# Second-matmul phase of the first two superblocks: a fourth hybrid product, with new placement of staging, scratch and partial-sum buffers

A Trainium2 kernel in Tile, reviewed for correctness before it was run.

## The reference

~~~python
import numpy as np
from scipy.special import erf
def setup_inputs():
    batch, m, k, h, n = 16, 512, 768, 3072, 768
    return {
        "x": np.random.randn(batch, m, k).astype(np.float32),
        "w1": np.random.randn(k, h).astype(np.float32),
        "b1": np.random.randn(h).astype(np.float32),
        "w2": np.random.randn(h, n).astype(np.float32),
    }
def reference(x: np.ndarray, w1: np.ndarray, b1: np.ndarray,
              w2: np.ndarray) -> np.ndarray:
    y = np.matmul(x, w1) + b1
    y = 0.5 * y * (1.0 + erf(y / np.sqrt(2.0)))
    return np.matmul(y, w2).astype(np.float32)
import numpy as _np_drawn
_drawn = setup_inputs
def setup_inputs():
    _np_drawn.random.seed(137043012)
    return _drawn()
~~~

## The kernel before

This version passed the check below.

Parts that the change does not touch are left out, as marked.

~~~python
from contextlib import ExitStack
import concourse.bass as bass
import concourse.tile as tile
from concourse import bass_utils, mybir
from concourse._compat import with_exitstack
from concourse.masks import make_identity
FP32 = mybir.dt.float32
F16 = mybir.dt.float16
P = 128
ADD = mybir.AluOpType.add
SUB = mybir.AluOpType.subtract
GELU = mybir.ActivationFunctionType.Gelu
PSUM = bass.MemoryType.PSUM
B11, B21, T1, B22, T3, T2, T4 = range(7)
RAW = {B11: (0, 0), T1: (0, 1), B21: (1, 0), B22: (1, 1)}
@with_exitstack
def kernel_body(
    ctx: ExitStack,
    tc: tile.TileContext,
    x: bass.AP,
    w1: bass.AP,
    b1: bass.AP,
    w2: bass.AP,
    out: bass.AP,
):
    nc = tc.nc
    B, M, K = x.shape
    H = w1.shape[1]
    N = w2.shape[1]
    R = B * M
    SB = 1024
    RH = SB // 2
    nsb = R // SB
    KQ = K // P // 2
    NH = H // P // 2
    N2 = N // 2
    NU = RH // P
# ... lines 38 to 41 left out
    NQ = NH // 2
    N4 = N2 // 2
    FQ = 2 * N4
    wp = ctx.enter_context(tc.tile_pool(name="wp", bufs=1))
    pp = ctx.enter_context(tc.tile_pool(name="pp", bufs=1, space=PSUM))
    dp = ctx.enter_context(tc.tile_pool(name="dp", bufs=1, space=bass.MemoryType.DRAM))
    w1s = [dp.tile([P, 7 * KQ * P], F16, name=f"w1s{n}") for n in range(NH)]
    w2s = {(p, q): dp.tile([P, NQ, N4], F16, name=f"w2s{p}{q}")
           for p in range(1, 8) for q in range(1, 8)}
    ONE = 2
    WB = NQ * N4
    SBUFS = NH * RH
    LB = NQ * 2 * P
    RING = 10
    PAR = 2 * RH * N2 // P
    GR = 4 * NH * RH
    XT_N, XS_N = 4 * KQ * RH, 3 * KQ * RH
    WT_N = 7 * KQ * P
    W2_N = 2 * NH * N4
    GS_N = NH * P
# ... lines 62 to 73 left out
    arena = wp.tile([P, max(o_w2 + 4 * W2_N, o_par + 4 * PAR)], F16, name="arena")
    def cut(off, n, pattern=None, **dims):
        ap = arena[:, off:off + n]
        return ap.rearrange(pattern, **dims) if pattern else ap
    def halves(off):
        return [cut(off + h * (GR // 2), GR // 2, "p (c a r) -> p c a r", c=NH, a=2)
                for h in range(2)]
    Gs = [halves(0), halves(GR)]
    def g_of(sb):
        return Gs[min(sb, 1)]
    def xt_at(off):
        return cut(off, XT_N, "p (a c r) -> p a c r", a=2, c=2 * KQ)
    def xs_at(off):
        return [cut(off + k * (XS_N // 3), XS_N // 3, "p (c r) -> p c r", c=KQ)
                for k in range(3)]
    XTs = {0: xt_at(o_x0), 1: xt_at(o_x1)}
    XSs = {0: xs_at(o_x0 + XT_N), 1: xs_at(o_x1 + XT_N)}
    for sb in range(2, nsb):
        XTs[sb] = xt_at(sb % 2 * XT_N)
        XSs[sb] = xs_at(2 * XT_N)
    def wt_at(off):
        return cut(off, WT_N)
    def w1_raw(wt):
        return wt[:, 0:4 * KQ * P].rearrange("p (k c) -> p k c", c=2 * P)
    def w1_op(wt, slot):
# ... lines 99 to 101 left out
        return wt[:, slot * KQ * P:(slot + 1) * KQ * P].rearrange("p (k c) -> p k c", c=P)
    o_wt2 = 2 * XT_N + XS_N
    wt_own = [wt_at(o_wt + k * WT_N) for k in range(3)]
    W2P = 2 * W2_N
    o_far = [o_w2 + W2P, o_w2 + W2P + WT_N, o_w2 + W2P + 2 * WT_N, o_w2 + W2P - WT_N]
    slots = dict(enumerate([wt_at(o_wt + k * WT_N) for k in range(3)] + [wt_at(o) for o in o_far]))
    slots.update({7: slots[0], 8: slots[1], 9: slots[2], 10: slots[3], 11: slots[4]})
    wt_late = [wt_at(o_wt2), wt_at(o_wt2 + WT_N)] + wt_own[:2]
    wt_far = [wt_at(o_lev + 8 * RH + k * WT_N) for k in range(3)]
    assert 8 * RH + 3 * WT_N <= 8 * LB
    xh_late = [cut(o_wt2 + 2 * WT_N + k * K, K) for k in range(3)]
    pws = [cut(o_pw + k * 1024, 1024).bitcast(FP32) for k in range(3)]
    ring = [cut(o_ring + k * WB, WB, "p (c n) -> p c n", c=NQ) for k in range(RING)]
    GA, GB = [cut(o_sum + k * SBUFS, SBUFS, "p (c r) -> p c r", c=NH) for k in range(2)]
    lev = [[cut(o_lev + (4 * b + k) * LB, LB, "p (c r) -> p c r", c=NQ) for k in range(4)]
           for b in range(2)]
    lev0 = [cut(o_par + PAR + k * LB, LB, "p (c r) -> p c r", c=NQ) for k in range(4)]
    par = [cut(o_par + k * PAR, PAR).bitcast(FP32).rearrange(
        "p (r t h n) -> p r t h n", r=2, t=2, h=2) for k in range(4)]
    def tmp_at(off):
        return cut(off, 4 * RH).bitcast(FP32).rearrange("p (a r) -> p a r", a=2)
    tmps = [tmp_at(o_par + 3 * k * PAR) for k in range(2)]
    tmps0 = [tmp_at(o_lev + 4 * k * RH) for k in range(2)]
    tmps1 = [tmp_at(o_tmp + 4 * k * RH) for k in range(2)]
    o_stage = o_wt + 2 * WT_N
    stage = [cut(o_stage + k * WB, WB, "p (c n) -> p c n", c=NQ)
             for k in range((o_x0 - o_stage) // WB)]
    w2rows = [cut(o_w2 + k * W2P, W2P, "p (c n) -> p c n", c=NH) for k in range(2)]
    w2v = {}
    for k, pair in enumerate(((B11, T3), (B21, B22))):
        for m, slot in enumerate(pair):
            w2v[slot] = w2rows[k][:, :, m * N2:(m + 1) * N2].rearrange("p c (h n) -> p h c n", h=2)
    for slot, off in ((T2, o_x0), (T1, o_x0 + W2_N + 2 * GS_N), (T4, o_x1 + XT_N)):
        w2v[slot] = cut(off, W2_N, "p (h c n) -> p h c n", h=2, c=NH)
    GS = [cut(o, GS_N, "p (c r) -> p c r", c=NH)
          for o in (o_x0 + W2_N, o_x0 + W2_N + GS_N, o_x1, o_x1 + GS_N)]
    osbs = [cut(o, PAR).bitcast(FP32).rearrange("p (a n) -> p a n", a=2)
            for o in (o_wt, o_x1 + 2 * GS_N)]
    par1, par4 = [cut(o, PAR).bitcast(FP32).rearrange("p (r t h n) -> p r t h n", r=2, t=2, h=2)
                  for o in (o_wt, o_x1 + 2 * GS_N)]
    par11 = cut(o_w2, W2P).bitcast(FP32).rearrange("p (c n) -> p c n", c=NH)[:, 0:8, 0:N4].rearrange(
        "p (r t h) n -> p r t h n", r=2, t=2)
    osbs1 = [cut(XT_N + k * PAR, PAR).bitcast(FP32).rearrange("p (a n) -> p a n", a=2)
             for k in range(2)]
    def lev_strip(c, r):
        return [Gs[0][k // 2][:, c:c + NQ, k % 2, r:r + 2 * P] for k in range(4)]
    b1t = wp.tile([P, 2 * NH], FP32, name="b1t")
    ident = wp.tile([P, P], F16, name="ident")
    bX = [pp.tile([P, 512], FP32, name=f"bX{k}") for k in range(2)]
    bY = [pp.tile([P, 512], FP32, name=f"bY{k}") for k in range(2)]
    bZ = pp.tile([P, 512], FP32, name="bZ")
    bW = pp.tile([P, 512], FP32, name="bW")
    bT = [pp.tile([P, 2 * KQ, P], F16, name=f"bT{k}") for k in range(2)]
    with tc.manual_schedule():
        soon, queue, late, slow = [], [], [], []
        def tt(o, a, b, op):
            nc.vector.tensor_tensor(out=o, in0=a, in1=b, op=op)
        def later(n, f, q=None):
            (queue if q is None else q).append((70 + n * 0.52, f))
        def sums(ns):
            for q in (soon, queue):
                while q and ns >= q[0][0] * 0.6:
                    ns -= q[0][0]
                    q.pop(0)[1]()
        def flush(q):
            while q:
                q.pop(0)[1]()
        wts = {}
        def hi_of(n):
            sb, k = divmod(n, NH)
            return k if sb < ONE else k // 2 + NQ * (k % 2)
        def load_wt(n):
            hi = hi_of(n)
            if n >= NH:
                sb, k = divmod(n, NH)
                wts[n] = wt_far[k - 4] if 4 <= k < 7 else wt_late[(sb + 2 + k - 7 * (k > 6)) % 4]
                nc.sync.dma_start(out=wts[n], in_=w1s[hi][:])
                return
            wts[n] = slots[n]
            nc.gpsimd.dma_start(out=w1_raw(wts[n]), in_=w1r[:, :, 2 * hi * P:2 * (hi + 1) * P])
        def keep(n):
            nc.sync.dma_start(out=w1s[hi_of(n)][:], in_=wts[n])
        def prep_wt(n, ks=()):
            o = {s: w1_op(wts[n], s) for s in range(7)}
            early = ((T3, B22, T1, SUB), (T2, T3, B11, ADD), (T4, B21, T2, SUB), (T1, T1, B11, SUB))
            usual = ((T3, B22, T1, SUB), (T1, T1, B11, SUB), (T2, B22, T1, SUB), (T4, B21, T2, SUB))
            for d, a, b, op in [early[k] for k in ks] if ks else usual:
                later(KQ * P, lambda d=d, a=a, b=b, op=op: tt(o[d], o[a], o[b], op), soon)
        def load_w2(k, c0, c1):
            nc.gpsimd.dma_start(out=w2rows[k][:, c0:c1, :], in_=w2r[:, k, c0:c1, :])
        W2C = 3
        def prep_w2(d, c, q):
            a, b = {T1: (T3, B11), T2: (B22, T1), T3: (B22, T3), T4: (B21, T2)}[d]
            o = [w2v[s][:, :, c:c + W2C, :] for s in (d, a, b)]
            later(2 * W2C * N4, lambda: tt(*o, SUB), q)
        SLOT = {1: B11, 2: B21, 3: B22, 4: T4, 5: T1, 6: T2, 7: T3}
        staged = [0]
        puts, raws = [], []
        def quarters(p):
            w = w2v[SLOT[p]]
            return w[:, 0, 0:NQ, :], w[:, 1, 0:NQ, :], w[:, 0, NQ:NH, :], w[:, 1, NQ:NH, :]
        def split_w2(p, t=None, q=None):
            b11, b12, b21, b22 = quarters(p)
            def put(q, src):
                nc.sync.dma_start(out=w2s[p, q][:], in_=src)
            if t is None:
                t = {n: stage[(staged[0] + k) % len(stage)] for k, n in enumerate((7, 5, 6, 4))}
                staged[0] += 4
            for n, a, b in ((7, b22, b12), (5, b12, b11), (6, b22, t[5]), (4, b21, t[6])):
                def f(n=n, a=a, b=b):
                    tt(t[n], a, b, SUB)
                    puts.append(lambda: put(n, t[n]))
                later(WB, f, slow if q is None else q)
            return t
        def raw_w2(p):
            b11, _, b21, b22 = quarters(p)
            for n, b in ((1, b11), (2, b21), (3, b22)):
                raws.append(lambda p=p, n=n, b=b: nc.sync.dma_start(out=w2s[p, n][:], in_=b))
        ORDER = (1, 6, 2, 7, 5, 4, 3)
        w2_order = [(ORDER[0], q) for q in (1, 2, 5, 6)]
        for i in range(1, 8):
            for d, q in ((0, 1), (1, 7), (0, 5), (1, 3), (0, 6), (1, 4), (0, 2)):
                if 0 <= i - d < 7:
                    w2_order.append((ORDER[i - d], q))
        w2_at = {pq: n for n, pq in enumerate(w2_order)}
        def ring_of(sb, n):
            return ring[((sb - ONE) * 49 + n) % RING]
        def load_ring(sb, n):
            if n < 49 and sb < nsb:
                nc.sync.dma_start(out=ring_of(sb, n), in_=w2s[w2_order[n]][:])
        xhs = {}
        def xh_of(sb, t):
            if sb < ONE:
                return cut(sb * GR + GR // 2 + t * K, K)
            return xh_late[t % 3]
        def load_x(sb, t):
            xhs[t] = xh_of(sb, t)
            nc.gpsimd.dma_start(out=xhs[t], in_=xr[:, sb * 8 + t, :])
        def xT_of(sb, t):
            return XTs[sb][:, t // NU, :, (t % NU) * P:(t % NU + 1) * P]
        def transpose_dma(sb, t):
            nc.sync.dma_start_transpose(out=xT_of(sb, t), in_=xhs[t])
        def copy_halves(out, in_):
            for c in (slice(0, KQ), slice(KQ, 2 * KQ)):
                nc.scalar.copy(out=out[:, c, :], in_=in_[:, c, :])
        def transpose_pe(sb, t, copy=nc.scalar.copy):
            for kc in range(2 * KQ):
                nc.tensor.transpose(out=bT[t % 2][:, kc, :], in_=xhs[t][:, kc * P:(kc + 1) * P],
                                    identity=ident[:])
            copy(out=xT_of(sb, t), in_=bT[t % 2][:])
        def blocks(sb):
            XT = XTs[sb]
            return [XT[:, a, c:c + KQ, :] for a in range(2) for c in (0, KQ)]
        def x_sums(sb, q, r=slice(0, RH), ks=range(4)):
            A11, A12, A21, A22 = [a[:, :, r] for a in blocks(sb)]
            S1, S2, S4 = [a[:, :, r] for a in XSs[sb]]
            n = KQ * len(range(RH)[r])
            ops = ((S1, A21, A22, ADD), (S2, S1, A11, SUB), (A21, A11, A21, SUB), (S4, A12, S2, SUB))
            for k in ks:
                later(n, lambda k=k: tt(*ops[k]), q)
        def g_sum(k, U, c0=0, c1=NH, q=None):
            G1, G2 = g_of(U // NU)
            r = slice(U % NU * P, (U % NU + 1) * P)
            g11, g21 = G1[:, c0:c1, 0, r], G1[:, c0:c1, 1, r]
            g12, g22 = G2[:, c0:c1, 0, r], G2[:, c0:c1, 1, r]
            s = [t[:, c0:c1, :] for t in GS]
            a, b, op = ((g21, g22, ADD), (s[0], g11, SUB), (g11, g21, SUB), (g12, s[1], SUB))[k]
            later((c1 - c0) * P, lambda: tt(s[k], a, b, op), q)
        G1, G2 = Gs[1]
        OPERAND = {1: G1[:, :, 0, :], 2: G2[:, :, 0, :], 3: GB, 4: G2[:, :, 1, :],
                   5: GA, 6: GB, 7: G1[:, :, 1, :]}
        def half_sums(c, ks=(0, 1, 2)):
            g11, g21, g22 = G1[:, c, 0, :], G1[:, c, 1, :], G2[:, c, 1, :]
            n = len(range(NH)[c]) * RH
            for k in ks:
                o, a, b, op = ((GA[:, c, :], g21, g22, ADD), (GB[:, c, :], GA[:, c, :], g11, SUB),
                               (g21, g11, g21, SUB))[k]
                later(n, lambda o=o, a=a, b=b, op=op: tt(o, a, b, op))
        def s4_sum(r, h):
            c, rr = slice(h * NQ, (h + 1) * NQ), slice(r * 2 * P, (r + 1) * 2 * P)
            later(NQ * 2 * P, lambda: tt(GB[:, c, rr], G2[:, c, 0, rr], GB[:, c, rr], SUB))
        def lev_of(i):
            return lev[(i - 1) % 2] if i else lev0
        def lev_sums(i, c0=0, c1=NQ, ks=(0, 1, 2, 3), q=None, p=None, levs=None):
            A = OPERAND[ORDER[i] if p is None else p]
            a11, a12 = A[:, c0:c1, 0:2 * P], A[:, NQ + c0:NQ + c1, 0:2 * P]
            a21, a22 = A[:, c0:c1, 2 * P:RH], A[:, NQ + c0:NQ + c1, 2 * P:RH]
            s = [t[:, c0:c1, :] for t in (lev_of(i) if levs is None else levs)]
            for k in ks:
                a, b, op = ((a21, a22, ADD), (s[0], a11, SUB), (a11, a21, SUB),
                            (a12, s[1], SUB))[k]
                later((c1 - c0) * 2 * P, lambda k=k, a=a, b=b, op=op: tt(s[k], a, b, op), q)
        class Unit1:
            F = RH
            C = KQ
            def __init__(self, g, sb, k):
                self.g, self.sb, self.k = g, sb, k
                self.hi = hi_of(sb * NH + k)
                self.wt = wts[k if sb < ONE else sb * NH + k]
                self.G = g_of(sb)
                self.XS = XSs[sb]
            def mm(self, p, dst, first, c0, c1):
                A11, A12, A21, A22 = blocks(self.sb)
                a, slot = {1: (A11, B11), 2: (A12, B21), 3: (self.XS[2], B22), 4: (A22, T4),
                           5: (self.XS[0], T1), 6: (self.XS[1], T2), 7: (A21, T3)}[p]
                for c in range(c0, c1):
                    nc.tensor.matmul(out=dst[:, 0:RH], lhsT=w1_op(self.wt, slot)[:, c, :],
                                     rhs=a[:, c, :], start=first and c == 0,
                                     stop=c == self.C - 1, skip_group_check=True)
            def alloc(self):
                self.tmp = (tmps1 if self.sb < ONE else
                            tmps0 if self.sb > ONE and self.k < 4 else tmps)[self.g % 2]
            def c12(self):
                return self.tmp[:, 0, :]
            def c22(self):
                return self.tmp[:, 1, :]
            def right_done(self):
                hi = self.hi
                nc.scalar.activation(out=self.G[1][:, hi, :, :], in_=self.tmp, func=GELU,
                                     bias=b1t[:, 2 * hi + 1:2 * hi + 2])
            def left_done(self, row, bank):
                hi = self.hi
                nc.scalar.activation(out=self.G[0][:, hi, row, :], in_=bank[:, 0:RH], func=GELU,
                                     bias=b1t[:, 2 * hi:2 * hi + 1])
        class Unit2:
            F = N2
            C = NH
            def __init__(self, g, sb, u):
                self.g, self.sb, self.u = g, sb, u
                self.lean = sb > 0
                self.o = (osbs1 if self.lean else osbs)[u % 2]
            def mm(self, p, dst, first, c0, c1):
                if self.lean and p in (1, 2, 4):
                    return
                r = slice(self.u * P, (self.u + 1) * P)
                G1, G2 = g_of(self.sb)
                w = w2v[SLOT[p]]
                for c in range(c0, c1):
                    a = {1: G1[:, c, 0, r], 2: G2[:, c, 0, r], 4: G2[:, c, 1, r],
                         3: GS[3][:, c, :], 5: GS[0][:, c, :], 6: GS[1][:, c, :],
                         7: GS[2][:, c, :]}[p]
                    nc.tensor.matmul(out=dst[:, 0:N2], lhsT=a, rhs=w[:, :, c, :],
                                     start=first and c == 0, stop=c == self.C - 1,
                                     skip_group_check=True)
            def alloc(self):
                pass
            def rows(self, o):
                return o[:, self.u // 2, self.u % 2].rearrange("p h n -> p (h n)")
            def c12(self):
                return self.o[:, 0, N2:N]
            def c22(self):
                return self.o[:, 1, N2:N]
            def right_done(self):
                c0 = N2 if self.lean else 0
                nc.sync.dma_start(out=orr[:, self.sb * 8 + self.u, c0:N], in_=self.o[:, 0, c0:N])
            def left_done(self, row, bank):
                if self.lean and row == 0:
                    return
                if self.lean:
                    tt(self.o[:, 1, 0:N2], bank[:, 0:N2], self.rows(par4), ADD)
                else:
                    nc.scalar.copy(out=self.o[:, row, 0:N2], in_=bank[:, 0:N2])
                if row == 1:
                    nc.sync.dma_start(out=orr[:, self.sb * 8 + NU + self.u, :],
                                      in_=self.o[:, 1, :])
        units3 = {}
        class Unit3:
            F = FQ
            C = 2 * NQ
            def __init__(self, g, sb, i):
                self.g, self.sb, self.i = g, sb, i
                self.p = ORDER[i]
                units3[self.p] = self
                add, dst = {1: (None, 0), 6: (0, 1), 2: (0, 0), 7: (1, 2), 5: (None, 3),
                            3: (1, 1), 4: (2, 0)}[self.p]
                self.add = None if add is None else par[add]
                self.dst = par[dst]
                self.alloc = lambda: None
            def mm(self, q, dst, first, c0, c1, ts=(0, 1)):
                A = OPERAND[self.p]
# ... lines 382 to 384 left out
                for c in range(NQ):
                    for t in ts:
                        r = slice(t * P, (t + 1) * P)
                        rr = slice((2 + t) * P, (3 + t) * P)
                        a = {1: A[:, c, r], 2: A[:, NQ + c, r], 4: A[:, NQ + c, rr],
                             3: s[3][:, c, r], 5: s[0][:, c, r], 6: s[1][:, c, r],
                             7: s[2][:, c, r]}[q]
                        nc.tensor.matmul(out=dst[:, t * N4:(t + 1) * N4], lhsT=a,
                                         rhs=w[:, c, :],
                                         start=first and c == 0 and t == ts[0],
# ... lines 395 to 402 left out
            def quarter(self, o, r, h):
                return o[:, r, :, h, :]
            def bank(self, b):
                return b[:, 0:FQ].rearrange("p (t n) -> p t n", t=2)
            def c12(self):
# ... lines 408 to 412 left out
            def store(self, r):
# ... lines 414 to 416 left out
                eng.dma_start(out=orr[:, s0:s0 + 2, right * N2:(right + 1) * N2],
                              in_=self.dst[:, r].rearrange("p t h n -> p t (h n)"))
            def store_quarter(self, r, h):
                s0 = self.sb * 8 + 2 * r
                c0 = N2 + h * N4
                nc.sync.dma_start(out=orr[:, s0:s0 + 2, c0:c0 + N4], in_=self.dst[:, r, :, h, :])
            @property
            def ends(self):
                return self.sb + 1 == nsb and self.p == ORDER[-1]
            def left_done(self, row, bank):
                o = self.quarter(self.dst, row, 0)
                if self.add is None:
                    nc.scalar.copy(out=o, in_=self.bank(bank))
                else:
                    nc.vector.tensor_tensor(out=o, in0=self.bank(bank),
                                            in1=self.quarter(self.add, row, 0), op=ADD)
                if row == 1:
                    self.finish()
            def finish(self):
                if not self.ends and self.p in (2, 3, 4):
                    self.store(0)
                    self.store(1)
                if self.p == 5:
                    for r in range(2):
                        later(2 * N2, lambda r=r: tt(par[1][:, r], par[1][:, r], par[3][:, r],
                                                     ADD), soon)
            def c22_sum(self, r):
                tt(par[3][:, r], par[2][:, r], par[3][:, r], ADD)
                self.store(r)
        class UnitH(Unit3):
            def __init__(self, g, sb, m):
                self.g, self.sb, self.p = g, sb, HYBRID[m]
                self.lev, self.w = hyb_lev[m], dict(hyb_w[self.p])
                b11, _, b21, b22 = quarters(self.p)
                self.w.update({1: b11, 2: b21, 3: b22})
                self.add = par1 if self.p == 2 else None
                self.dst = {1: par1, 4: par4, 2: par11}[self.p]
                self.alloc = lambda: None
            def mm(self, q, dst, first, c0, c1):
                A, s = OPERAND[self.p], self.lev
                for c in range(NQ):
                    for t in range(2):
                        r = slice(t * P, (t + 1) * P)
                        rr = slice((2 + t) * P, (3 + t) * P)
                        a = {1: A[:, c, r], 2: A[:, NQ + c, r], 4: A[:, NQ + c, rr],
                             3: s[3][:, c, r], 5: s[0][:, c, r], 6: s[1][:, c, r],
                             7: s[2][:, c, r]}[q]
                        nc.tensor.matmul(out=dst[:, t * N4:(t + 1) * N4], lhsT=a,
                                         rhs=self.w[q][:, c, :],
                                         start=first and c == 0 and t == 0,
                                         stop=c == NQ - 1, skip_group_check=True)
            def finish(self):
                if self.p == 2:
                    for n in range(NU):
                        nc.gpsimd.dma_start(
                            out=orr[:, self.sb * 8 + n, 0:N2].rearrange("p (h n) -> p h n", h=2),
                            in_=self.dst[:, n // 2, n % 2])
        HYBRID = (1, 4, 2)
        hyb_lev = [lev_strip(0, 0), lev_strip(NQ, 0), lev_strip(0, 2 * P)]
        hyb_w = {}
        def wb_at(off):
            return cut(off, WB, "p (c n) -> p c n", c=NQ)
        def p1(u, c0, c1):
            u.mm(1, bX[u.g % 2], True, c0, c1)
        def copy_xy(u):
            if isinstance(u, Unit2) and u.lean:
                nc.scalar.copy(out=bY[u.g % 2][:, 0:u.F], in_=u.rows(par1))
                return
            nc.scalar.copy(out=bY[u.g % 2][:, 0:u.F], in_=bX[u.g % 2][:, 0:u.F])
        def add_c22(u):
            w = u.pw[0]
            if isinstance(u, Unit3):
                nc.vector.tensor_tensor(out=u.c22(), in0=u.bank(bY[u.g % 2]), in1=u.bank(w), op=ADD)
            else:
                nc.vector.tensor_tensor(out=u.c22(), in0=bY[u.g % 2][:, 0:u.F],
                                        in1=w[:, 0:u.F], op=ADD)
        def p7(u):
            u.mm(7, bY[u.g % 2], False, 0, u.C)
            add_c22(u)
            if isinstance(u, Unit3) and u.ends:
                u.store_quarter(1, 1)
                u.left_done(1, bY[u.g % 2])
        def p5(u):
            u.mm(5, bW, True, 0, u.C)
            w = pws[u.g % 2]
            nc.scalar.copy(out=w[:, 0:u.F], in_=bW[:, 0:u.F])
            u.pw = [w, w]
            if isinstance(u, Unit3) and u.add is not None:
                u.pw[0] = pws[2]
                nc.vector.tensor_tensor(out=u.bank(u.pw[0]), in0=u.bank(bW),
                                        in1=u.quarter(u.add, 1, 1), op=ADD)
        def p3(u):
            u.mm(3, bZ, False, 0, u.C)
            w = u.pw[1]
            if isinstance(u, Unit3):
                nc.vector.tensor_tensor(out=u.c12(), in0=u.bank(bZ), in1=u.bank(w), op=ADD)
                if u.ends:
                    u.store(0)
            else:
                nc.vector.tensor_tensor(out=u.c12(), in0=bZ[:, 0:u.F], in1=w[:, 0:u.F], op=ADD)
        def p4(u):
            if isinstance(u, Unit3) and u.ends:
                u.last(bX)
                return
            u.mm(4, bY[u.g % 2], False, 0, u.C)
            u.left_done(1, bY[u.g % 2])
        def p6(u):
            u.mm(6, bY[u.g % 2], False, 0, u.C)
            on_act = isinstance(u, Unit3) or (isinstance(u, Unit2) and u.lean) or (isinstance(u, Unit1) and u.sb >= ONE and u.g % 2)
            if isinstance(u, Unit3) and u.add is not None:
                nc.vector.tensor_tensor(out=u.bank(bZ), in0=u.bank(bY[u.g % 2]),
                                        in1=u.quarter(u.add, 0, 1), op=ADD)
            elif on_act:
                nc.scalar.copy(out=bZ[:, 0:u.F], in_=bY[u.g % 2][:, 0:u.F])
            else:
                nc.vector.tensor_copy(out=bZ[:, 0:u.F], in_=bY[u.g % 2][:, 0:u.F])
        def p2(u):
            u.mm(2, bX[u.g % 2], False, 0, u.C)
            u.alloc()
            u.left_done(0, bX[u.g % 2])
        def period(i, j, fill):
            if isinstance(j, Unit1) and isinstance(i, Unit3):
                p1(i, 0, i.C)
                copy_xy(i)
# ... lines 541 to 619 left out
        banks = {(0, 0): (bX[0], bY[0]), (1, 0): (bX[1], bY[1]),
                 (0, 1): (bW, bZ), (1, 1): (bX[1], bY[1])}
        def plain(n, row, side, half, r=slice(0, RH)):
            slot = ((B11, T1), (B21, B22))[half][side]
            for c in range(KQ):
                nc.tensor.matmul(out=banks[n, row][side][:, r], lhsT=w1_op(wts[n], slot)[:, c, :],
                                 rhs=blocks(0)[2 * row + half][:, c, r],
                                 start=half == 0 and c == 0 and r.start == 0,
                                 stop=half == 1 and c == KQ - 1, skip_group_check=True)
        def plain_done(n, row, side):
            nc.scalar.activation(out=Gs[0][side][:, n, row, :], in_=banks[n, row][side][:, 0:RH],
                                 func=GELU, bias=b1t[:, 2 * n + side:2 * n + side + 1])
# ... lines 632 to 701 left out
        KEEP = {at[1, 0]: range(7), at[0, 7] + 1: (7,), at[0, 8]: (8,), at[0, 9]: (9,), at[0, 10]: (10,), at[0, 11]: (11,)}
# ... lines 703 to 749 left out
        def fill_mm1(sb, k, slot):
# ... lines 751 to 772 left out
            if slot == 5:
                for m in {0: (3, 4), 1: (5, 6, 7), 2: (8,), 3: (9,), 4: (10,), 8: (11,)}.get(k, ()):
                    if sb * NH + m not in wts:
                        load_wt(sb * NH + m)
                if k >= 3:
                    for m in range(2 * (k - 3), min(2 * (k - 2), RING)):
                        load_ring(sb, m)
            if slot == 6:
                flush(soon)
        def drain(slot):
            while puts:
                puts.pop(0)()
            if slot > 1:
                for f in raws[:2]:
                    f()
                del raws[:2]
        def fill_mm2_one(sb, U, slot):
            if slot == 1:
                flush(queue)
                g_sum(2, U, q=soon)
                if U == 0:
                    g_sum(3, U, q=soon)
                flush(soon)
                if U == 0:
                    for p in (1, 2, 3, 5, 6, 7, 4):
                        raw_w2(p)
                    for p in (5, 6, 7, 3):
                        split_w2(p)
                    hyb_w[1] = split_w2(1)
            drain(slot)
            if slot == 2:
                soon.extend(late)
                late.clear()
                if U + 1 < NU:
                    g_sum(0, U + 1, q=soon)
            if slot == 3 and U > 0:
                g_sum(3, U, q=soon)
            if slot == 4 and U + 1 < NU:
                g_sum(1, U + 1, q=soon)
            if U + 1 == NU and slot == 2:
                lev_sums(None, p=HYBRID[0], levs=hyb_lev[0])
            if slot > 1:
                sums(1200)
            if slow and (U and slot > 1 or slot > 4):
                slow.pop(0)[1]()
                if slow and slot == 6:
                    slow.pop(0)[1]()
            if slot == 6 and U + 1 == NU:
                flush(slow)
                flush(queue)
        def fill_hyb(sb, m, slot):
            drain(slot)
            if m == 0 and slot == 1:
                o = (o_x0 + W2_N, o_x0 + W2_N + WB, o_wt + PAR, o_wt + PAR + WB)
                hyb_w[4] = split_w2(4, dict(zip((5, 6, 7, 4), map(wb_at, o))), queue)
                lev_sums(None, p=HYBRID[1], levs=hyb_lev[1])
            if m == 1 and slot == 1:
                lev_sums(None, p=HYBRID[2], levs=hyb_lev[2])
                o = (o_x1, o_x1 + WB)
                hyb_w[2] = split_w2(2, dict(zip((5, 6, 7, 4), [wb_at(k) for k in o] +
                                                [stage[staged[0] % len(stage)], hyb_w[1][7]])), queue)
            if m == 2 and slot == 2:
                for k in (0, 1):
                    g_sum(k, NU)
            if slot > 0:
                sums(1200)
            if slot == 6:
                flush(queue)
                if m == 2:
                    load_next_x(2, range(3))
        def fill_lean(sb, k, slot):
            U = NU + k
            drain(slot)
            if slot == 1:
                flush(queue)
                g_sum(2, U, q=soon)
                flush(soon)
            if slot == 2 and k + 1 < NU:
                g_sum(0, U + 1, q=soon)
            if slot == 3:
                g_sum(3, U, q=soon)
            if slot == 4 and k + 1 < NU:
                g_sum(1, U + 1, q=soon)
            if slot > 1:
                sums(1200)
            if k == 0 and slot == 6:
                for t in range(3):
                    transpose_dma(2, t)
                load_next_x(2, range(3, 6))
            if k == 1 and slot == 2:
                for n in range(2):
                    load_wt(2 * NH + n)
            if k == 1 and slot == 4:
                for t in range(3, 6):
                    transpose_dma(2, t)
# ... lines 868 to 870 left out
                    transpose_dma(2, t)
            if k == 3 and slot == 4:
                x_sums(2, soon)
            if k == 3 and slot == 5:
                for n in (2, 3):
                    load_wt(2 * NH + n)
            if slot == 6 and k == NU - 1:
                flush(soon)
                flush(queue)
                drain(slot)
        def fill_mm2_two(sb, k, slot):
            if k == 0:
                if slot == 1:
                    lev_sums(0, NQ - 1, NQ, (0, 1), soon)
                    flush(soon)
                    lev_sums(0, NQ - 1, NQ, (2, 3), soon)
                    half_sums(slice(NQ - 1, NQ), (0, 1))
                    lev_sums(1, 3, NQ - 1)
                if slot == 6:
                    flush(queue)
                    half_sums(slice(NH - 1, NH), (0, 1))
                    lev_sums(1, NQ - 1, NQ)
                    flush(queue)
                    lev_sums(2, 3, NQ)
                    for m in (NQ - 2, NQ - 1):
                        half_sums(slice(m, m + NQ + 1, NQ), (2,))
            elif slot == 1:
                if k in (2, 3, 4, 5):
                    lev_sums(k + 1)
                if k == 4:
                    s4_sum(1, 1)
# ... lines 902 to 905 left out
            if k == 1 and slot < 4:
                sums(300)
            elif k > 0 or slot > 1:
                sums(1200)
            if slot == 6 and k > 0:
# ... lines 911 to 944 left out
_INS = ['x', 'w1', 'b1', 'w2']
_OUTS = [((16, 512, 768), 'float32')]
def kernel(**inputs):
# ... lines 948 to 954 left out
    for name in _INS:
# ... lines 956 to 959 left out
        args.append(nc.dram_tensor(f"in_{name}_dram", a.shape, _mybir.dt.from_np(a.dtype), kind="ExternalInput").ap())
    for i, (shape, dtype) in enumerate(_OUTS):
        dt = _mybir.dt.from_np(_np.dtype(dtype))
        args.append(nc.dram_tensor(f"out_{i}_dram", shape, dt, kind="ExternalOutput").ap())
# ... lines 964 to 969 left out
~~~

## The change

The first superblock's second product (A12·B21) moves out of the plain `Unit2` units into a two-level hybrid unit, as superblock 1 already does for products 1, 4 and 2. `HYBRID` becomes four (superblock, product) pairs. `Unit2` then parks its product 1 in `par02`, and the hybrid unit adds product 2 and stores the upper-left quarter. To make room, six staging buffers replace the earlier set, some split weights are kept in place while others are reloaded from DRAM, and the level sums are written into dead strips of `Gs[0]`. The remaining weight splits move to the lean units.

~~~diff
--- before.py
+++ after.py
@@ -122,9 +122,9 @@
         return cut(off, 4 * RH).bitcast(FP32).rearrange("p (a r) -> p a r", a=2)
     tmps = [tmp_at(o_par + 3 * k * PAR) for k in range(2)]
     tmps0 = [tmp_at(o_lev + 4 * k * RH) for k in range(2)]
     tmps1 = [tmp_at(o_tmp + 4 * k * RH) for k in range(2)]
-    o_stage = o_wt + 2 * WT_N
+    o_stage = o_wt + 2 * N + PAR
     stage = [cut(o_stage + k * WB, WB, "p (c n) -> p c n", c=NQ)
              for k in range((o_x0 - o_stage) // WB)]
     w2rows = [cut(o_w2 + k * W2P, W2P, "p (c n) -> p c n", c=NH) for k in range(2)]
     w2v = {}
@@ -134,18 +134,30 @@
     for slot, off in ((T2, o_x0), (T1, o_x0 + W2_N + 2 * GS_N), (T4, o_x1 + XT_N)):
         w2v[slot] = cut(off, W2_N, "p (h c n) -> p h c n", h=2, c=NH)
     GS = [cut(o, GS_N, "p (c r) -> p c r", c=NH)
           for o in (o_x0 + W2_N, o_x0 + W2_N + GS_N, o_x1, o_x1 + GS_N)]
-    osbs = [cut(o, PAR).bitcast(FP32).rearrange("p (a n) -> p a n", a=2)
-            for o in (o_wt, o_x1 + 2 * GS_N)]
-    par1, par4 = [cut(o, PAR).bitcast(FP32).rearrange("p (r t h n) -> p r t h n", r=2, t=2, h=2)
-                  for o in (o_wt, o_x1 + 2 * GS_N)]
+    osbs = [[cut(o, n).bitcast(FP32) for o, n in zip(oo, (2 * N2, 2 * N))]
+            for oo in ((o_x1 + 2 * GS_N + 2 * N + 2 * N2, o_wt),
+                       (o_x1 + 2 * GS_N + 2 * N, o_x1 + 2 * GS_N))]
+    assert 2 * N + 4 * N2 <= PAR
+    par02, par1, par4 = [cut(o, PAR).bitcast(FP32).rearrange(
+        "p (r t h n) -> p r t h n", r=2, t=2, h=2) for o in (o_wt + 2 * N, 2 * XT_N, o_x1 + 2 * GS_N)]
     par11 = cut(o_w2, W2P).bitcast(FP32).rearrange("p (c n) -> p c n", c=NH)[:, 0:8, 0:N4].rearrange(
         "p (r t h) n -> p r t h n", r=2, t=2)
-    osbs1 = [cut(XT_N + k * PAR, PAR).bitcast(FP32).rearrange("p (a n) -> p a n", a=2)
-             for k in range(2)]
-    def lev_strip(c, r):
-        return [Gs[0][k // 2][:, c:c + NQ, k % 2, r:r + 2 * P] for k in range(4)]
+    osbs1 = [[cut(XT_N + k * PAR, 2 * N2).bitcast(FP32),
+              cut(XT_N + k * PAR + 2 * N2, 2 * N).bitcast(FP32)] for k in range(2)]
+    def strip(h, a, c, r):
+        return Gs[0][h][:, c:c + NQ, a, r:r + 2 * P]
+    def wb_at(off):
+        return cut(off, WB, "p (c n) -> p c n", c=NQ)
+    hyb_lev = [[strip(0, 0, 0, 0), strip(1, 1, 0, 0), Gs[0][1][:, 0:NQ, 0, 2 * P:RH], strip(1, 1, NQ, 0)],
+               [strip(0, 1, 0, 0), strip(0, 0, NQ, 0), strip(0, 1, NQ, 0), strip(0, 0, 0, 2 * P)],
+               [strip(0, 1, 0, 2 * P), strip(0, 0, NQ, 2 * P), strip(0, 1, NQ, 2 * P),
+                strip(1, 1, NQ, 2 * P)],
+               [strip(0, 0, 0, 0), strip(0, 1, 0, 0), strip(0, 0, NQ, 0), strip(0, 1, NQ, 0)]]
+    hyb_w = {2: {7: stage[0], 5: stage[1], 6: stage[2], 4: stage[5]},
+             1: dict(zip((7, 4, 5, 6), map(wb_at, (o_x0 + W2_N, o_x0 + W2_N + WB, o_x1, o_x1 + WB)))),
+             4: {7: wb_at(o_x1), 4: wb_at(o_x1 + WB), 5: stage[3], 6: stage[4]}}
     b1t = wp.tile([P, 2 * NH], FP32, name="b1t")
     ident = wp.tile([P, P], F16, name="ident")
     bX = [pp.tile([P, 512], FP32, name=f"bX{k}") for k in range(2)]
     bY = [pp.tile([P, 512], FP32, name=f"bY{k}") for k in range(2)]
@@ -194,26 +206,25 @@
             a, b = {T1: (T3, B11), T2: (B22, T1), T3: (B22, T3), T4: (B21, T2)}[d]
             o = [w2v[s][:, :, c:c + W2C, :] for s in (d, a, b)]
             later(2 * W2C * N4, lambda: tt(*o, SUB), q)
         SLOT = {1: B11, 2: B21, 3: B22, 4: T4, 5: T1, 6: T2, 7: T3}
-        staged = [0]
         puts, raws = [], []
         def quarters(p):
             w = w2v[SLOT[p]]
             return w[:, 0, 0:NQ, :], w[:, 1, 0:NQ, :], w[:, 0, NQ:NH, :], w[:, 1, NQ:NH, :]
-        def split_w2(p, t=None, q=None):
+        def split_w2(p, t, q=None):
             b11, b12, b21, b22 = quarters(p)
             def put(q, src):
                 nc.sync.dma_start(out=w2s[p, q][:], in_=src)
-            if t is None:
-                t = {n: stage[(staged[0] + k) % len(stage)] for k, n in enumerate((7, 5, 6, 4))}
-                staged[0] += 4
+            t = {n: stage[k] for n, k in zip((7, 5, 6, 4), t)}
             for n, a, b in ((7, b22, b12), (5, b12, b11), (6, b22, t[5]), (4, b21, t[6])):
                 def f(n=n, a=a, b=b):
                     tt(t[n], a, b, SUB)
                     puts.append(lambda: put(n, t[n]))
                 later(WB, f, slow if q is None else q)
-            return t
+        def load_w2s(p, qs):
+            for q in qs:
+                nc.sync.dma_start(out=hyb_w[p][q], in_=w2s[p, q][:])
         def raw_w2(p):
             b11, _, b21, b22 = quarters(p)
             for n, b in ((1, b11), (2, b21), (3, b22)):
                 raws.append(lambda p=p, n=n, b=b: nc.sync.dma_start(out=w2s[p, n][:], in_=b))
@@ -269,8 +280,11 @@
             later((c1 - c0) * P, lambda: tt(s[k], a, b, op), q)
         G1, G2 = Gs[1]
         OPERAND = {1: G1[:, :, 0, :], 2: G2[:, :, 0, :], 3: GB, 4: G2[:, :, 1, :],
                    5: GA, 6: GB, 7: G1[:, :, 1, :]}
+        HYBRID = ((0, 2), (1, 1), (1, 4), (1, 2))
+        def operand(sb, p):
+            return OPERAND[p] if sb else Gs[0][1][:, :, 0, :]
         def half_sums(c, ks=(0, 1, 2)):
             g11, g21, g22 = G1[:, c, 0, :], G1[:, c, 1, :], G2[:, c, 1, :]
             n = len(range(NH)[c]) * RH
             for k in ks:
@@ -281,10 +295,11 @@
             c, rr = slice(h * NQ, (h + 1) * NQ), slice(r * 2 * P, (r + 1) * 2 * P)
             later(NQ * 2 * P, lambda: tt(GB[:, c, rr], G2[:, c, 0, rr], GB[:, c, rr], SUB))
         def lev_of(i):
             return lev[(i - 1) % 2] if i else lev0
-        def lev_sums(i, c0=0, c1=NQ, ks=(0, 1, 2, 3), q=None, p=None, levs=None):
-            A = OPERAND[ORDER[i] if p is None else p]
+        def lev_sums(i, c0=0, c1=NQ, ks=(0, 1, 2, 3), q=None, m=None):
+            A = OPERAND[ORDER[i]] if m is None else operand(*HYBRID[m])
+            levs = None if m is None else hyb_lev[m]
             a11, a12 = A[:, c0:c1, 0:2 * P], A[:, NQ + c0:NQ + c1, 0:2 * P]
             a21, a22 = A[:, c0:c1, 2 * P:RH], A[:, NQ + c0:NQ + c1, 2 * P:RH]
             s = [t[:, c0:c1, :] for t in (lev_of(i) if levs is None else levs)]
             for k in ks:
@@ -330,15 +345,15 @@
                 self.g, self.sb, self.u = g, sb, u
                 self.lean = sb > 0
                 self.o = (osbs1 if self.lean else osbs)[u % 2]
             def mm(self, p, dst, first, c0, c1):
-                if self.lean and p in (1, 2, 4):
+                if p == 2 or self.lean and p in (1, 4):
                     return
                 r = slice(self.u * P, (self.u + 1) * P)
                 G1, G2 = g_of(self.sb)
                 w = w2v[SLOT[p]]
                 for c in range(c0, c1):
-                    a = {1: G1[:, c, 0, r], 2: G2[:, c, 0, r], 4: G2[:, c, 1, r],
+                    a = {1: G1[:, c, 0, r], 4: G2[:, c, 1, r],
                          3: GS[3][:, c, :], 5: GS[0][:, c, :], 6: GS[1][:, c, :],
                          7: GS[2][:, c, :]}[p]
                     nc.tensor.matmul(out=dst[:, 0:N2], lhsT=a, rhs=w[:, :, c, :],
                                      start=first and c == 0, stop=c == self.C - 1,
@@ -347,24 +362,23 @@
                 pass
             def rows(self, o):
                 return o[:, self.u // 2, self.u % 2].rearrange("p h n -> p (h n)")
             def c12(self):
-                return self.o[:, 0, N2:N]
+                return self.o[0]
             def c22(self):
-                return self.o[:, 1, N2:N]
+                return self.o[1][:, N2:N]
             def right_done(self):
-                c0 = N2 if self.lean else 0
-                nc.sync.dma_start(out=orr[:, self.sb * 8 + self.u, c0:N], in_=self.o[:, 0, c0:N])
+                nc.sync.dma_start(out=orr[:, self.sb * 8 + self.u, N2:N], in_=self.o[0])
             def left_done(self, row, bank):
-                if self.lean and row == 0:
+                if row == 0:
+                    if not self.lean:
+                        nc.scalar.copy(out=self.rows(par02), in_=bank[:, 0:N2])
                     return
                 if self.lean:
-                    tt(self.o[:, 1, 0:N2], bank[:, 0:N2], self.rows(par4), ADD)
+                    tt(self.o[1][:, 0:N2], bank[:, 0:N2], self.rows(par4), ADD)
                 else:
-                    nc.scalar.copy(out=self.o[:, row, 0:N2], in_=bank[:, 0:N2])
-                if row == 1:
-                    nc.sync.dma_start(out=orr[:, self.sb * 8 + NU + self.u, :],
-                                      in_=self.o[:, 1, :])
+                    nc.scalar.copy(out=self.o[1][:, 0:N2], in_=bank[:, 0:N2])
+                nc.sync.dma_start(out=orr[:, self.sb * 8 + NU + self.u, :], in_=self.o[1])
         units3 = {}
         class Unit3:
             F = FQ
             C = 2 * NQ
@@ -444,17 +458,17 @@
                 tt(par[3][:, r], par[2][:, r], par[3][:, r], ADD)
                 self.store(r)
         class UnitH(Unit3):
             def __init__(self, g, sb, m):
-                self.g, self.sb, self.p = g, sb, HYBRID[m]
+                self.g, (self.sb, self.p) = g, HYBRID[m]
                 self.lev, self.w = hyb_lev[m], dict(hyb_w[self.p])
                 b11, _, b21, b22 = quarters(self.p)
                 self.w.update({1: b11, 2: b21, 3: b22})
-                self.add = par1 if self.p == 2 else None
-                self.dst = {1: par1, 4: par4, 2: par11}[self.p]
+                self.add = {0: par02, 1: par1}[self.sb] if self.p == 2 else None
+                self.dst = {1: par1, 4: par4, 2: par11}[self.p] if self.sb else par02
                 self.alloc = lambda: None
             def mm(self, q, dst, first, c0, c1):
-                A, s = OPERAND[self.p], self.lev
+                A, s = operand(self.sb, self.p), self.lev
                 for c in range(NQ):
                     for t in range(2):
                         r = slice(t * P, (t + 1) * P)
                         rr = slice((2 + t) * P, (3 + t) * P)
@@ -470,13 +484,8 @@
                     for n in range(NU):
                         nc.gpsimd.dma_start(
                             out=orr[:, self.sb * 8 + n, 0:N2].rearrange("p (h n) -> p h n", h=2),
                             in_=self.dst[:, n // 2, n % 2])
-        HYBRID = (1, 4, 2)
-        hyb_lev = [lev_strip(0, 0), lev_strip(NQ, 0), lev_strip(0, 2 * P)]
-        hyb_w = {}
-        def wb_at(off):
-            return cut(off, WB, "p (c n) -> p c n", c=NQ)
         def p1(u, c0, c1):
             u.mm(1, bX[u.g % 2], True, c0, c1)
         def copy_xy(u):
             if isinstance(u, Unit2) and u.lean:
@@ -521,9 +530,9 @@
             u.mm(4, bY[u.g % 2], False, 0, u.C)
             u.left_done(1, bY[u.g % 2])
         def p6(u):
             u.mm(6, bY[u.g % 2], False, 0, u.C)
-            on_act = isinstance(u, Unit3) or (isinstance(u, Unit2) and u.lean) or (isinstance(u, Unit1) and u.sb >= ONE and u.g % 2)
+            on_act = isinstance(u, Unit3) or isinstance(u, Unit2) or (isinstance(u, Unit1) and u.sb >= ONE and u.g % 2)
             if isinstance(u, Unit3) and u.add is not None:
                 nc.vector.tensor_tensor(out=u.bank(bZ), in0=u.bank(bY[u.g % 2]),
                                         in1=u.quarter(u.add, 0, 1), op=ADD)
             elif on_act:
@@ -795,11 +804,10 @@
                 flush(soon)
                 if U == 0:
                     for p in (1, 2, 3, 5, 6, 7, 4):
                         raw_w2(p)
-                    for p in (5, 6, 7, 3):
-                        split_w2(p)
-                    hyb_w[1] = split_w2(1)
+                    for p, t in ((6, (0, 1, 2, 3)), (1, (4, 5, 0, 1)), (4, (2, 3, 4, 5)), (2, (0, 1, 2, 5))):
+                        split_w2(p, t)
             drain(slot)
             if slot == 2:
                 soon.extend(late)
                 late.clear()
@@ -808,10 +816,12 @@
             if slot == 3 and U > 0:
                 g_sum(3, U, q=soon)
             if slot == 4 and U + 1 < NU:
                 g_sum(1, U + 1, q=soon)
+            if U + 2 == NU and slot == 5:
+                lev_sums(None, m=0)
             if U + 1 == NU and slot == 2:
-                lev_sums(None, p=HYBRID[0], levs=hyb_lev[0])
+                lev_sums(None, m=1, ks=(0, 1, 2))
             if slot > 1:
                 sums(1200)
             if slow and (U and slot > 1 or slot > 4):
                 slow.pop(0)[1]()
@@ -822,24 +832,27 @@
                 flush(queue)
         def fill_hyb(sb, m, slot):
             drain(slot)
             if m == 0 and slot == 1:
-                o = (o_x0 + W2_N, o_x0 + W2_N + WB, o_wt + PAR, o_wt + PAR + WB)
-                hyb_w[4] = split_w2(4, dict(zip((5, 6, 7, 4), map(wb_at, o))), queue)
-                lev_sums(None, p=HYBRID[1], levs=hyb_lev[1])
+                load_w2s(1, (7, 4))
+                lev_sums(None, m=1, ks=(3,))
+            if m == 0 and slot == 4:
+                load_w2s(1, (5, 6))
             if m == 1 and slot == 1:
-                lev_sums(None, p=HYBRID[2], levs=hyb_lev[2])
-                o = (o_x1, o_x1 + WB)
-                hyb_w[2] = split_w2(2, dict(zip((5, 6, 7, 4), [wb_at(k) for k in o] +
-                                                [stage[staged[0] % len(stage)], hyb_w[1][7]])), queue)
-            if m == 2 and slot == 2:
+                lev_sums(None, m=2)
+            if m == 2 and slot == 1:
+                load_w2s(4, (7, 4))
+                lev_sums(None, m=3, ks=(0, 1, 2))
+            if m == 2 and slot == 4:
+                lev_sums(None, m=3, ks=(3,))
+            if m == 3 and slot == 2:
                 for k in (0, 1):
                     g_sum(k, NU)
             if slot > 0:
                 sums(1200)
             if slot == 6:
                 flush(queue)
-                if m == 2:
+                if m == 3:
                     load_next_x(2, range(3))
         def fill_lean(sb, k, slot):
             U = NU + k
             drain(slot)
@@ -852,10 +865,15 @@
             if slot == 3:
                 g_sum(3, U, q=soon)
             if slot == 4 and k + 1 < NU:
                 g_sum(1, U + 1, q=soon)
+            if k == 0 and slot == 4:
+                for p, t in ((7, (1, 2, 3, 4)), (5, (0, 5, 1, 2)), (3, (3, 4, 0, 5))):
+                    split_w2(p, t)
             if slot > 1:
                 sums(1200)
+            if slow and (k or slot > 3):
+                slow.pop(0)[1]()
             if k == 0 and slot == 6:
                 for t in range(3):
                     transpose_dma(2, t)
                 load_next_x(2, range(3, 6))
@@ -876,8 +894,9 @@
                     load_wt(2 * NH + n)
             if slot == 6 and k == NU - 1:
                 flush(soon)
                 flush(queue)
+                flush(slow)
                 drain(slot)
         def fill_mm2_two(sb, k, slot):
             if k == 0:
                 if slot == 1:
~~~

## The check

The check is the build for the chip, then a run in the instruction-level simulator with its race detector on. The run must end, and the outputs must be finite and agree with the reference within bounds. The ways it can end:

A. it passes
B. a data race: two accesses to the same memory (SBUF, PSUM or DRAM) that nothing orders, a PSUM bank conflict among them
C. a semaphore race: a wait that different increments can meet, or an increment or clear that is not ordered with a wait and can change what the wait sees
D. deadlock or hang: instructions wait on each other for ever, whether the build finds the cycle, the simulator stops, or the run times out
E. NaN or inf turns up in an output or on the way
F. wrong values: finite, but they differ from the reference by more than the check allows
G. a read of memory that was never written or still holds another tile's data, or an access out of bounds
H. the build refuses the kernel: no space, an operand or instruction that the hardware rules do not allow, or a check of the builder such as low-precision accumulation
I. the chip stops the program with an error

## The review, before the run

Sizes: KQ=3, NH=12, NQ=6, NU=4, N2=384, N4=192, WB=1152, PAR=3072, WT_N=2688, XT_N=6144. Nearly everything lives in one `arena` tile. Tile orders overlapping accesses in traced order, so the main danger is an overwrite traced before a needed read. `w2_order` and the `g_sum` placement imply the usual period: p1(i), p7(j), p5(i), p3(j), p6(i), p4(j), p2(i), with `fill` after each product but p1(i), and j the previous unit.

**Stages.** Six are needed, so `o_x0 - o_wt` must be at least 4608 + 6·1152 = 11520. The offsets are not shown. Three weight slots plus `tmps1` would give 12160, which fits.
- The first 16 slow operations use stages 0-5, 0-5, then 0, 1, 2, 5. They are popped 3, 6, 6 and 1 over U=0..3, and each put is drained one slot later, so no stage is reused before its DMA is traced.
- Stages 0, 1, 2, 5 keep product 2, and stages 3, 4 keep 5 and 6 of product 4, as `hyb_w` says.
- In the lean units stage 5 is first rewritten in k=1, after p4 of m=3 at k=0 slot 5. The 12 operations end in k=2, before `load_wt` refills the slot under stage 0 at k=3 slot 5.

**Reloads.** `load_w2s(1, (7, 4))` lands in GS[0] and GS[1] after p5 and p6 of U=3. `(5, 6)` lands in GS[2] and GS[3] after p3 of U=3 at m=0 slot 3. Product 4's reloads follow the last use of product 1's 5 and 6. Safe.

**Partial sums.**
- `par02` (o_wt+1536..4608) touches neither `osbs` nor stage 0. Its in-place add works quarter by quarter.
- `par1` covers Gs[0][1] chunks 0..2. It is first written at m=1 slot 6, after m=0 is finished. It is last read at k=3 slot 0, before `x_sums` at slot 4.
- `par11` covers only B11 chunks 0..7. T3 is intact for the later split.

**PSUM.** Skipping p2 leaves bX holding the closed product 1. The bY and bZ accumulation pattern is unchanged, and the ACT copy in p6 was already used.

**Level-sum strips.**
- m=0 strips 0, 1 and 3 use rows 0:256 of G11 and G22. They are queued after p4 of U=1, the last reader. Safe.
- m=1, m=2 and m=3 reuse dead strips. Safe.
- m=0 strip 2 is `Gs[0][1][:, 0:NQ, 0, 2 * P:RH]`, which is G12, chunks 0..5, rows 256..511. It overwrites its own operand a21. That is harmless to the hybrid unit, but G12 has another reader.

**Least trusted place: that strip against `g_sum(3, 3)`.** At U=2 slot 5, `lev_sums(None, m=0)` queues all four sums. Each costs 70 + 1536·0.52 ≈ 869, so `sums(1200)` pops one at slot 5 and one at slot 6. Sums 2 and 3 remain, and U=3 slot 1 begins with `flush(queue)`, so sum 2 is issued there.

Only at U=3 slot 3 does `if slot == 3 and U > 0: g_sum(3, U, q=soon)` run. It computes `(g12, s[1], SUB)` with g12 = G2[:, 0:12, 0, 384:512]. By then chunks 0..5 hold a11 − a21 instead of G12. It cannot have run earlier, because GS[3] is busy until p3 of U=2 at that same slot. Only U=2's own sum, at U=2 slot 3, escapes.

GS[3] for U=3 is therefore wrong in half its chunks. p3 of U=3 multiplies it by B22 into bZ, then into `o[0]`, then to output rows 384..511, columns 384..767 of batch 0. The error per element is a sum over 768 channels of (another row's activation − 2·the right one)·w, about as large as the output itself. It is finite. Tile orders these overlapping vector operations in traced order, so the race detector has nothing to report. Before the change the strips covered rows 0:256 only, so this could not happen.

Chances: A 5%, B 2%, C 1%, D 2%, E 1%, F 82%, G 2%, H 4%, I 1%.

Forecast: F

## The result

The version gave wrong values.

~~~text
output 0 (16, 512, 768): relative error 8.592e-02 (under 2e-2 is asked for); farthest at (0, 452, 649): 4022.2333984375 for -676.3858032226562
~~~

## The repair

A later version passed the same check. Against the failing version:

~~~diff
--- before.py
+++ after.py
@@ -812,19 +812,21 @@
                 soon.extend(late)
                 late.clear()
                 if U + 1 < NU:
                     g_sum(0, U + 1, q=soon)
             if slot == 3 and U > 0:
                 g_sum(3, U, q=soon)
             if slot == 4 and U + 1 < NU:
                 g_sum(1, U + 1, q=soon)
             if U + 2 == NU and slot == 5:
-                lev_sums(None, m=0)
+                lev_sums(None, m=0, ks=(0, 1, 3))
+            if U + 1 == NU and slot == 4:
+                lev_sums(None, m=0, ks=(2,))
             if U + 1 == NU and slot == 2:
                 lev_sums(None, m=1, ks=(0, 1, 2))
             if slot > 1:
                 sums(1200)
             if slow and (U and slot > 1 or slot > 4):
                 slow.pop(0)[1]()
                 if slow and slot == 6:
                     slow.pop(0)[1]()
             if slot == 6 and U + 1 == NU:
@@ -865,19 +867,19 @@
             if slot == 3:
                 g_sum(3, U, q=soon)
             if slot == 4 and k + 1 < NU:
                 g_sum(1, U + 1, q=soon)
             if k == 0 and slot == 4:
                 for p, t in ((7, (1, 2, 3, 4)), (5, (0, 5, 1, 2)), (3, (3, 4, 0, 5))):
                     split_w2(p, t)
             if slot > 1:
                 sums(1200)
-            if slow and (k or slot > 3):
+            if slow and (k and slot in (2, 4, 6) or slot > 4):
                 slow.pop(0)[1]()
             if k == 0 and slot == 6:
                 for t in range(3):
                     transpose_dma(2, t)
                 load_next_x(2, range(3, 6))
             if k == 1 and slot == 2:
                 for n in range(2):
                     load_wt(2 * NH + n)
             if k == 1 and slot == 4:
~~~

## Which parts matter

Each of these was run through the same check:

- only the part of the repair at lines 821 to 821 (from `lev_sums(None, m=0)`) of the failing version: passed the check
- only the part of the repair at lines 874 to 874 (from `if slow and (k or slot > 3):`) of the failing version: gave wrong values, as before

## Why

**The overwritten operand.** Superblock 0's G12 is `Gs[0][1][:, :, 0, :]`, which is also what `operand(0, 2)` returns for hybrid m=0. The third entry of `hyb_lev[0]`, `Gs[0][1][:, 0:NQ, 0, 2 * P:RH]`, is G12, chunks 0..5, rows 256..511. `lev_sums` with k=2 takes `(a11, a21, SUB)`, and a21 is exactly that region, so the sum is written in place over G12. The hybrid unit tolerates this, because its `mm` reads a11, a12 and a22 directly and a21 only through the level sums. The plain `Unit2` path does not: `g_sum` k=3 computes `(g12, s[1], SUB)` over all 12 chunks of G12.

**Order of events.**
- At U=2, `if U + 2 == NU and slot == 5:` queues all four sums of m=0. Each is priced at 70 + 1536·0.52 ≈ 869, so one `sums(1200)` call issues one of them.
- The k=2 sum is issued no later than U=3 slot 1, where `flush(queue)` empties the queue.
- At U=3 slot 3, `if slot == 3 and U > 0:` queues `g_sum(3, U, q=soon)`. For U=3 it reads G12 rows 384..511. In chunks 0..5 it finds G12[row−256] − G12[row].
- U=2's own sum, at U=2 slot 3, was traced before the overwrite. U=0 and U=1 use rows 0..255. Only U=3 is hit.

**How the message follows.** `GS[3]` feeds product 3 alone, `p3` adds it into `bZ`, and `c12` is `self.o[0]`, which `right_done` stores to columns `N2:N`. For U=3 of superblock 0 that is batch 0, rows 384..511, columns 384..767. The farthest element, (0, 452, 649), lies inside.

The size fits as well. The injected term is a sum over 768 channels of (a − 2b)·w, with a and b two activations. With pre-activation variance near 769, an activation has mean square near 384 and squared mean near 122. The term's variance is then about 768·(5·384 − 4·122) ≈ 1.10e6, against about 3072·384 ≈ 1.18e6 for the output, a ratio of about 0.965 in root mean square. The block is 128·384 of 8192·768 elements, or 1/128, and 0.965·√(1/128) ≈ 0.085. If the relative error is a ratio of norms, this agrees with the reported 8.592e-02.

**The repair.** The hunk at line 821 splits the sums. k = 0, 1 and 3 stay at U=2 slot 5, and k=2 is queued at `if U + 1 == NU and slot == 4:`. `g_sum(3, U, q=soon)` is added at slot 3, and `sums` serves `soon` before `queue` with budget enough for it, so G12 is read first. The late sum is still issued in time, since U=3 slot 6 ends in `flush(queue)`, before the hybrid unit needs it. k=3 needs only a12 and the k=1 result, so moving k=2 behind it breaks nothing.

This hunk alone passed the check. It cures the fault, because the overwrite now follows the last read. The hunk at line 874, which thins out the `slow` operations in the lean units, gave wrong values by itself, as before. It has nothing to do with the fault.

**Not settled.** The tool prints only one element and one ratio, so that no other element is wrong is inferred from the size and the passing run. The formula of the relative error is not shown. The code that calls the fill functions is among the lines left out, and the slot order is inferred from their use.

## On a chip

A chip would give the same wrong block, silently. The overwrite and the later read are VectorE instructions issued in that order, as the code shows, and the Trainium skill's "TensorE: Matmul & The Clock Gate" describes the Vector queue as strictly first-in, first-out. No chip run is shown.

## The review in hindsight

The review named the cause, the failing unit and the letter. The deciding step was to ask who else reads the overwritten strip after noting that it "overwrites its own operand a21. That is harmless to the hybrid unit, but G12 has another reader." It then placed the two in traced order: the sum issued by U=3 slot 1 through `flush(queue)`, the read at U=3 slot 3 through `g_sum(3, U, q=soon)`.

Its prediction of rows 384..511 and columns 384..767 of batch 0 contains the reported farthest element, and "about as large as the output itself" fits the reported ratio. Its remark that the race detector would stay quiet matches a run that ended in a value mismatch. No real flaw shows in the step that decided the letter. One supporting sentence was too broad: before the change `lev_strip(0, 2 * P)` also covered rows 256..511, but its sums were queued in `fill_hyb` at m=1, after the last `g_sum` of superblock 0, so the conclusion drawn from it stands.

## What to carry to other kernels

When a result is written in place over one of its operands, or scratch is laid over data called dead, list every reader of that region in every phase, not only those of the unit that owns the scratch. Place the last read and the first write in the order they are issued. With deferred work queues, the place of issue is where the queue is popped or flushed, not where the work is appended. Two instructions in order on one engine can give a wrong value that a race detector does not report.
